# A change to a kernel

A Trainium2 kernel in Tile for eight cores. Each change is traced through the code before it is run; then its result is given, and at the end why.

## The inputs

From the reference program:

~~~python
D_MODEL = 1024
BATCH = 1
SEQ = 256
DEPTH = 2
D_MIX = D_MODEL
GMLP_HEADS = 8
FNET_GROUPS = 8
GMLP_WIDTH = D_MIX // 2
FNET_WIDTH = D_MIX - GMLP_WIDTH
GMLP_HEAD_DIM = GMLP_WIDTH // GMLP_HEADS
FNET_GROUP_DIM = FNET_WIDTH // FNET_GROUPS
CHUNK = 128
IN_COLS = 2 * GMLP_WIDTH + FNET_WIDTH
PEER_HEADS = 8
PEER_KEYS = 128
PEER_EXPERTS = PEER_KEYS * PEER_KEYS
PEER_TOPK = 16
PEER_QDIM = 256
PEER_HALF = PEER_QDIM // 2
PEER_BLOCK = 128
N_MOD = 6
EPS = 1e-6
kernel_name = 'hybrid_gmlp_fnet_peer_adaln'
_drawn_inputs = setup_float32
def setup_float32(seed: int = 0) -> dict:
    key = jax.random.key(0)
    ks = jax.random.split(key, 22)
    def nrm(k, shape, scale):
        return jax.random.normal(k, shape, jnp.float32) * scale
    L, D = DEPTH, D_MODEL
    return {
        'x': nrm(ks[0], (BATCH, SEQ, D), 1.0),
        'c': nrm(ks[1], (BATCH, D), 1.0),
        'mod_w': nrm(ks[2], (L, D, N_MOD * D), D ** -0.5),
        'mod_b': nrm(ks[3], (L, N_MOD * D), 0.02),
        'norm1_g': 1.0 + nrm(ks[4], (L, D), 0.02),
        'w_in': nrm(ks[5], (L, D, IN_COLS), D ** -0.5),
        'gmlp_ws': nrm(ks[6], (L, GMLP_HEADS, CHUNK, CHUNK), CHUNK ** -0.5),
        'gmlp_bs': 1.0 + nrm(ks[7], (L, GMLP_HEADS, CHUNK), 0.02),
        'fnet_w': nrm(ks[8], (L, FNET_GROUPS, FNET_GROUP_DIM, FNET_GROUP_DIM), FNET_GROUP_DIM ** -0.5),
        'fnet_b': nrm(ks[9], (L, FNET_GROUPS, FNET_GROUP_DIM), 0.02),
        'gain_a': 1.0 + nrm(ks[10], (L, GMLP_WIDTH), 0.02),
        'gain_b': 1.0 + nrm(ks[11], (L, FNET_WIDTH), 0.02),
        'w_out': nrm(ks[12], (L, D_MIX, D), D_MIX ** -0.5),
        'norm2_g': 1.0 + nrm(ks[13], (L, D), 0.02),
        'peer_wq': nrm(ks[14], (L, D, PEER_HEADS * PEER_QDIM), D ** -0.5),
        'peer_k1': nrm(ks[15], (L, PEER_HEADS, PEER_KEYS, PEER_HALF), PEER_HALF ** -0.5),
        'peer_k2': nrm(ks[16], (L, PEER_HEADS, PEER_KEYS, PEER_HALF), PEER_HALF ** -0.5),
        'peer_u': nrm(ks[17], (L, PEER_EXPERTS, D), D ** -0.5),
        'peer_v': nrm(ks[18], (L, PEER_EXPERTS, D), PEER_HEADS ** -0.5),
        'final_g': 1.0 + nrm(ks[19], (D,), 0.02),
    }
def setup_float32(seed=0):
    import zlib
    import numpy as np
    out = dict(_drawn_inputs(seed))
    spreads = {}
    factors = {'gmlp_bs': 12.944,
     'gain_a': 10.27,
     'gain_b': 9.858,
     'final_g': 22.987,
     'fnet_b': 2.849,
     'norm2_g': 13.752}
    for name, (base, spread) in spreads.items():
        noise = np.random.default_rng([zlib.crc32(name.encode()), seed]).standard_normal(out[name].shape)
        drawn = base * np.exp(spread * noise) if base else spread * noise
        out[name] = __import__('jax').numpy.asarray(drawn.astype(out[name].dtype))
    for name, factor in factors.items():
        out[name] = (out[name] * factor).astype(out[name].dtype)
    return out
def setup_inputs():
    return {k: jnp.asarray(v).astype(jnp.bfloat16) for k, v in setup_float32(0).items()}
~~~

## The kernel

This version passes the check below. Parts that the changes do not touch are left out, as marked.

~~~python
import math
import numpy as np
from concourse import mybir
import concourse.bass as bass
AF = mybir.ActivationFunctionType
OP = mybir.AluOpType
AX = mybir.AxisListType
BF = mybir.dt.bfloat16
F16 = mybir.dt.float16
F32 = mybir.dt.float32
U16 = mybir.dt.uint16
I32 = mybir.dt.int32
G8 = [list(range(8))]
EPS = 1e-6
def input_shard_spec():
    A = ("core_a", "core_b", "hbm")
    return {
        "gmlp_ws": (None, A, None, None),
        "gmlp_bs": (None, A, None),
        "fnet_w": (None, A, None, None),
        "fnet_b": (None, A, None),
        "peer_wq": (None, None, A),
# ... lines 23 to 27 left out
def _constants():
# ... lines 29 to 33 left out
    a2 = 2 * np.pi * np.outer(d, d) / 64.0
# ... lines 35 to 37 left out
    iota = np.tile(127 - np.arange(128)[None], (128, 1))
# ... lines 39 to 42 left out
BLOCKS = ((0, 2, 16), (2, 8, 5), (8, 16, 1))
NCAND = sum((a1 - a0) * nb for a0, a1, nb in BLOCKS)
def _tags():
    keys = np.tile(127 - np.arange(128), 2)
    pairs = np.concatenate([(255 - (16 * np.arange(a0, a1)[:, None] + np.arange(nb)[None])).ravel()
                            for a0, a1, nb in BLOCKS])
    return np.tile(np.concatenate([keys, pairs])[None], (128, 1)).astype(np.int32)
def kernel(tc, ins, outs):
    nc = tc.nc
    V, S, P, T, SY = nc.vector, nc.scalar, nc.gpsimd, nc.tensor, nc.sync
    E = mybir.EngineType
    cdram = nc.inline_tensor(_constants(), name="kconst")
    tdram = nc.inline_tensor(_tags(), name="ktags")
    SYNC = mybir.DependencyInfo(mybir.DependencyClass.Sync, mybir.DependencyReason.DATA)
    import contextlib
    with contextlib.ExitStack() as es:
        cp = es.enter_context(tc.sbuf_pool(name="cp", bufs=1))
        wk = es.enter_context(tc.sbuf_pool(name="wk", bufs=1))
        stg = es.enter_context(tc.sbuf_pool(name="stg", bufs=8))
        uvp = es.enter_context(tc.sbuf_pool(name="uvp", bufs=16))
        pt = es.enter_context(tc.psum_pool(name="pt", bufs=2))
# ... lines 64 to 66 left out
        def ps(shape, dt=F32, tag="m"):
            pool = {"t": pt, "m": pm, "o": po}[tag]
            return pool.tile(shape, dt, name="ps_" + tag, tag=tag)
        def coll(dst, src, pat, kind):
            with tc.collective(replica_groups=G8, shared_outs=[dst], sems=1) as cc:
                (r,) = cc.sems
                inc = cc.remote_dma_broadcast_einops(dst, src, remote_sem=r, **{kind: pat})
                cc.wait_inc(r, inc, acquire=[dst])
        def warm(n):
            pw = ps([128, 512], F32, "o")
            for _ in range(n):
                T.matmul(pw[:], dmw[:, 0:128], dmw[:], start=True, stop=True)
        paced = []
        def bulk(dst, src, depth=3, after=None):
            d = SY.dma_start(dst, src)
            if after is not None:
                tc.add_manual_dep(d.ins, after.ins.name, SYNC, reason="leave the queues to an exchange")
            if len(paced) >= depth:
                tc.add_manual_dep(d.ins, paced[-depth].ins.name, SYNC, reason="pace weight loads")
            paced.append(d)
        crow = cp.tile([8, 128], BF, name="crow")
        S.dma_start(crow[:], ins["c"][0].rearrange("(c p) -> c p", p=128))
        pida = S.partition_id()
        kc = cp.tile([128, 1536], F16, name="kc")
        SY.dma_start(kc[:, 0:512], cdram[:, 0:512])
        xin = wk.tile([128, 2, 1024], BF, name="xin", tag="at")
        for j in range(2):
            SY.dma_start(xin[:, j, :], ins["x"][0, 128 * j:128 * j + 128, :])
        pid = SY.partition_id()
        dmw = cp.tile([128, 512], BF, name="dmw")
        V.memset(dmw[:], 1.0)
        dmy = cp.tile([128, 4], F32, name="dmy")
        V.memset(dmy[:], 1.0)
        def table(func):
            S.activation(dmy[:, 0:1], dmy[:, 1:2], func)
        mw = [ins["mod_w"][l].rearrange("(c p) n -> p c n", p=128) for l in range(2)]
        wma = wk.tile([128, 8, 256], BF, name="wma", tag="gr", bufs=2)
        S.dma_start(wma[:], mw[0][:, :, bass.ds(pida * 256, 256)])
        table(AF.Gelu)
        id16, iota16, mask16 = kc[:, 0:128], kc[:, 128:256], kc[:, 256:384]
        rev16 = kc[:, 240:256]
        cd16 = kc[0:64, 384:512]
        csn = kc[:, 512:1536].rearrange("p (q c s) -> p q c s", q=2, c=2)
        rowa = cp.tile([28, 128], BF, name="rowa")
        rowb = cp.tile([42, 128], BF, name="rowb")
        P.memset(rowb[:], 0.0)
        P.dma_start(rowa[0:16, :], ins["norm1_g"][:].rearrange("l (c p) -> (l c) p", p=128))
        P.dma_start(rowb[0:16, :], ins["norm2_g"][:].rearrange("l (c p) -> (l c) p", p=128))
        P.dma_start(rowb[16:32, 0:64], ins["gain_a"][:].rearrange("l (c p) -> (l c) p", p=64))
        P.dma_start(rowb[16:32, 64:128], ins["gain_b"][:].rearrange("l (c p) -> (l c) p", p=64))
        P.dma_start(rowb[32:40, :], ins["final_g"][:].rearrange("(c p) -> c p", p=128))
        P.dma_start(rowb[40:42, 64:128], ins["fnet_b"][:].rearrange("l o p -> (l o) p"))
        tags = cp.tile([128, 256 + NCAND], I32, name="tags")
        SY.dma_start(rowa[16:18, :], ins["mod_b"][0, bass.ds(pid * 256, 256)].rearrange("(m p) -> m p", p=128))
        SY.dma_start(rowa[18:22, :], ins["mod_b"][0, bass.ds(pid * 512 + 2048, 512)].rearrange("(m p) -> m p", p=128))
        SY.dma_start(rowa[22:28, :], ins["mod_b"][1, bass.ds(pid * 768, 768)].rearrange("(m p) -> m p", p=128))
        win, wsr, k1r, k2r, fwr, bsr, wq, wout = {}, {}, {}, {}, {}, {}, {}, {}
        def load_small(l):
            win[l] = wk.tile([128, 8, 192], BF, name="win", tag="win")
            for q in (2, 1, 0):
                SY.dma_start(win[l][:, :, q * 64:(q + 1) * 64],
                             ins["w_in"][l].rearrange("(c p) n -> p c n", p=128)[:, :, bass.ds(pid * 64 + q * 512, 64)])
                if q == 2:
                    fwr[l] = cp.tile([64, 64], BF, name=f"fwr{l}")
                    SY.dma_start(fwr[l][:], ins["fnet_w"][l, 0])
            k1r[l] = cp.tile([128, 128], BF, name=f"k1r{l}")
            k2r[l] = cp.tile([128, 128], BF, name=f"k2r{l}")
            wsr[l] = cp.tile([128, 128], BF, name=f"wsr{l}")
            SY.dma_start(wsr[l][:], ins["gmlp_ws"][l, 0])
            bsr[l] = cp.tile([1, 128], BF, name=f"bsr{l}")
            SY.dma_start(bsr[l][:], ins["gmlp_bs"][l])
        def load_k(l):
            SY.dma_start(k1r[l][:], ins["peer_k1"][l, 0])
            SY.dma_start(k2r[l][:], ins["peer_k2"][l, 0])
        def load_q(l):
            wq[l] = wk.tile([128, 8, 256], BF, name="wq", tag="wq")
            for h in range(2):
                bulk(wq[l][:, 4 * h:4 * h + 4, :],
                     ins["peer_wq"][l, 512 * h:512 * h + 512, :].rearrange("(c p) n -> p c n", p=128))
        def load_wout(l):
            wout[l] = wk.tile([128, 8, 1024], BF, name="wout", tag="wout")
            for c in range(0, 1024, 256):
                for h in range(2):
                    bulk(wout[l][64 * h:64 * h + 64, :, c:c + 256],
                         ins["w_out"][l, 512 * h:512 * h + 512, c:c + 256].rearrange("(r p) d -> p r d", p=64), 3 + (l == 0))
        rawu, vv = {}, {}
        def load_u(l, e0=0, e1=16, after=None):
            for e in range(e0, e1):
                raw = stg.tile([128, 1024], BF, name="stg", tag="stg")
                bulk(raw[:], ins["peer_u"][l, e * 128:(e + 1) * 128, :], 3, after if e == e0 else None)
                rawu.setdefault(l, []).append(raw)
        def load_v(l, e0=0, e1=16):
            for e in range(e0, e1):
                t = uvp.tile([128, 1024], BF, name="vv", tag="vv")
                bulk(t[:], ins["peer_v"][l, e * 128:(e + 1) * 128, :])
                vv.setdefault(l, []).append(t)
        wmb, wm1 = [], []
        def load_mod0(after):
            for h in range(2):
                t = wk.tile([128, 4, 512], BF, name="wmb", tag=("w", "gs")[h], bufs=2)
                for q in range(2):
                    bulk(t[:, 2 * q:2 * q + 2], mw[0][:, 4 * h + 2 * q:4 * h + 2 * q + 2, bass.ds(pid * 512 + 2048, 512)],
                         4, None if h or q else after)
                wmb.append(t)
        def load_mod1():
            for k in range(8):
                t = stg.tile([128, 1024], BF, name="stg", tag="stg")
                bulk(t[:, 0:768], mw[1][:, k, bass.ds(pid * 768, 768)])
                wm1.append(t)
        load_small(0)
        SY.dma_start(kc[:, 512:1536], cdram[:, 512:1536])
        xown = cp.tile([32, 1024], BF, name="xown")
        for j in range(2):
            SY.dma_start(xown[16 * j:16 * j + 16, :], ins["x"][0, bass.ds(pid * 16 + 128 * j, 16), :])
        eps = cp.tile([128, 1], F32, name="eps")
        V.memset(eps[:], EPS)
        onb = cp.tile([128, 128], BF, name="onb")
        V.memset(onb[:], 1.0)
        mhalf = cp.tile([128, 2], F32, name="mhalf")
        V.memset(mhalf[:], -0.5)
        idb = cp.tile([128, 128], BF, name="idb")
        V.tensor_copy(idb[:], id16)
        mkb = cp.tile([128, 128], BF, name="mkb")
        V.tensor_copy(mkb[:], mask16)
        iox = cp.tile([128, 128, 8], BF, name="iox")
        P.tensor_copy(iox[:], iota16.unsqueeze(2).to_broadcast([128, 128, 8]))
        warm(6)
        prc = ps([128, 8], BF, "t")
        T.transpose(prc[:], crow[:], idb[0:8, 0:8])
        ccol = cp.tile([128, 8], F32, name="ccol")
        V.tensor_copy(ccol[:], prc[:])
        th = cp.tile([128, 8], F32, name="th")
        S.activation(th[:], ccol[:], AF.Tanh, scale=0.5)
        V.tensor_scalar(th[:], th[:], 0.5, 0.5, OP.mult, OP.add)
        V.tensor_tensor(th[:], th[:], ccol[:], OP.mult)
        sc2 = cp.tile([128, 8, 2], BF, name="sc2")
        V.tensor_copy(sc2[:, :, 0], th[:])
        V.tensor_tensor(sc2[:, :, 1], th[:], sc2[:, :, 0], OP.subtract)
        modlast = []
        def do_mod(name, n, lhs, bias):
            pmod = ps([128, n, 2], F32, "t")
            for m in range(n):
                for k in range(8):
                    T.matmul(pmod[:, m, :], lhs(k, m), sc2[:, k, :], start=(k == 0), stop=(k == 7))
            mo = cp.tile([128, n], F32, name="mo" + name)
            V.tensor_tensor(mo[:], pmod[:, :, 0], bias, OP.add)
            last = V.tensor_tensor(mo[:], mo[:], pmod[:, :, 1], OP.add)
            ma = cp.tile([128, 8, n], F32, name="ma" + name)
            modlast.append(last)
            coll(ma[:], mo[:], "R p f -> S p R f", "repeat")
            return ma[:].rearrange("p r m -> p (r m)")
        def scale1(name, m, g):
            a = cp.tile([128, 8], F32, name=name)
            V.scalar_tensor_tensor(a[:], m, 1.0, g, OP.add, OP.mult)
            return a[:]
        ssq = cp.tile([128, 2], F32, name="ssq")
        junk = wk.tile([128, 2, 1024], BF, name="junk", tag="w", bufs=2)
        r0 = cp.tile([128, 2], F32, name="r0")
        def rstd(dst, src, scale):
            V.tensor_scalar(dst, src, scale, EPS, OP.mult, OP.add)
            P.tensor_tensor(dst, dst, mhalf[:, 0:dst.shape[1]], OP.pow)
        xn = wk.tile([128, 2, 1024], F16, name="xn", tag="gs", bufs=2)
        def x_norm(j):
            S.activation(junk[:, j, :], xin[:, j, :], AF.Square, accum_out=ssq[:, j:j + 1])
            rstd(r0[:, j:j + 1], ssq[:, j:j + 1], 1.0 / 1024)
            return lambda: V.tensor_scalar(xn[:, j, :], xin[:, j, :], r0[:, j:j + 1], None, OP.mult)
        wsT, kT, wfc, uT, prep = {}, {}, {}, {}, {}
        def prep_small(l):
            pmx = ps([64, 2, 64], F32, "t")
            for q in range(2):
                T.matmul(pmx[:, q, :], cd16[:, q * 64:(q + 1) * 64], fwr[l][:], start=True, stop=True)
            mx = cp.tile([64, 128], F16, name=f"mx{l}")
            V.tensor_copy(mx[:], pmx[:].rearrange("p q e -> p (q e)"))
            wfT = wk.tile([64, 8, 128], BF, name="wfT")
            for g in range(2):
                pw = ps([64, 4, 128], BF, "t")
                for k in range(4):
                    T.transpose(pw[:, k, :], win[l][:, 4 * g + k, 128:192], idb[:])
                (V.tensor_copy if g else S.copy)(wfT[:, 4 * g:4 * g + 4], pw[:])
            prep[l] = (wfT, mx)
        def prep_w1(l):
            p1 = ps([128, 128], BF, "t")
            T.transpose(p1[:], wsr[l][:], idb[:])
            w1 = cp.tile([128, 128], BF, name=f"w1{l}")
            V.tensor_copy(w1[:], p1[:])
            wsT[l] = w1[:]
        def prep_small2(l):
            wfT, mx = prep[l]
            wfc[l] = cp.tile([128, 8, 128], F16, name=f"wfc{l}")
            for g in range(2):
                pf = ps([128, 4, 128], F32, "m")
                for k in range(4):
                    T.matmul(pf[:, k, :], wfT[:, g * 4 + k, :], mx[:], start=True, stop=True)
                (V.tensor_copy if g and not l else S.copy)(wfc[l][:, g * 4:g * 4 + 4, :], pf[:])
        def prep_k(l):
            p2 = ps([128, 2, 128], BF, "t")
            for i, src in enumerate((k1r[l], k2r[l])):
                T.transpose(p2[:, i, :], src[:], idb[:])
            w2 = cp.tile([128, 2, 128], BF, name=f"w2{l}")
            V.tensor_copy(w2[:], p2[:])
            kT[l] = (w2[:, 0, :], w2[:, 1, :])
        pend = []
        def u_turn(l, n):
            lst = uT.setdefault(l, [])
            for e in range(len(lst), min(16, len(lst) + n)):
                pu = ps([128, 8, 128], BF, "t")
                for c in range(8):
                    T.transpose(pu[:, c, :], rawu[l][e][:, c * 128:(c + 1) * 128], idb[:])
                lst.append(uvp.tile([128, 8, 128], BF, name="uT", tag="uT"))
                pend.append((lst[-1], pu))
        def u_out(engines):
            for e in engines:
                if pend:
                    t, pu = pend.pop(0)
                    (S.copy if e == "a" else V.tensor_copy)(t[:], pu[:])
        def prep_u(l, n, engines="a"):
            for i in range(n):
                u_turn(l, 1)
                u_out(engines[i % len(engines)])
        def bc(ap, n):
            return ap.unsqueeze(2).to_broadcast([128, 8, n])
        def bct(ap):
            return ap.unsqueeze(1).to_broadcast([128, 8, ap.shape[1]])
        def token_rms(scale, lhs, src, act):
            n = src.shape[2]
            sq = wk.tile([128, 8, 32], BF, name="sq", tag="sq")
            if act:
                for c in range(0, 8, 8 * 16 // n):
                    c1 = c + 8 * 16 // n
                    S.activation(sq[:, c:c1, 0:n], src[:, c:c1], AF.Square)
            else:
                V.tensor_tensor(sq[:, :, 0:n], src, src, OP.mult)
            pss = ps([128, n], F32, "m")
            for c in range(8):
                T.matmul(pss[:], lhs, sq[:, c, 0:n], start=(c == 0), stop=(c == 7))
            rr = wk.tile([128, 32], F32, name="rr", tag="rr", bufs=2)
            S.activation(rr[:, 0:n], pss[:], AF.Abs_reciprocal_sqrt, bias=eps[:], scale=scale)
            return rr[:, 0:n]
        xT = cp.tile([128, 8, 32], F32, name="xT")
        hlast = []
        def norm_mod(hg, a, b, t0, n):
            xv = xT[:, :, t0:t0 + n]
            xa = wk.tile([128, 8, 32], F32, name="xa", tag="xa")
            P.tensor_tensor(xa[:, :, 0:n], xv, bc(a, n), OP.mult)
            rr = token_rms(1.0 / 1024, onb[:], xv, True)
            table(AF.Gelu)
            V.tensor_tensor(xa[:, :, 0:n], xa[:, :, 0:n], bct(rr), OP.mult)
            h = wk.tile([128, 8, 32], F16, name="hown", tag="hown", bufs=2)
            hlast.append(V.tensor_tensor(h[:, :, 0:n], xa[:, :, 0:n], bc(b, n), OP.add))
            coll(hg, h[:, :, 0:n], "R p c t -> S p c R t", "repeat")
        def residual(pout, g, t0=0, n=32, c0=0, nc_=8):
            tmp = wk.tile([128, 8, 32], F32, name="rtmp", tag="rtmp", bufs=2)
            xv = xT[:, c0:c0 + nc_, t0:t0 + n]
            V.tensor_tensor(tmp[:, 0:nc_, 0:n], pout, g.unsqueeze(2).to_broadcast([128, nc_, n]), OP.mult)
            V.tensor_tensor(xv, xv, tmp[:, 0:nc_, 0:n], OP.add)
        def mixer(l, hc, hall, g1, turns, late_mod=None):
            uG = wk.tile([64, 256], F32, name="uG", tag="uG")
            vG = wk.tile([128, 2, 64], F32, name="vG", tag="vG")
            fF = wk.tile([128, 2, 128], F16, name="fF", tag="fF")
            vN = wk.tile([128, 2, 64], F16, name="vN", tag="vN")
            st = wk.tile([128, 2, 6], F32, name="st", tag="st")
            ag = wk.tile([128, 2, 2], F32, name="ag", tag="ag")
            rv = wk.tile([128, 2], F32, name="rv", tag="rv")
            yT = wk.tile([128, 256], F16, name="yT", tag="yT")
            def ychunks(p0, j0, nj):
                return yT[p0:p0 + 64, :].rearrange("p (s j i) -> p j s i", s=8, j=2)[:, j0:j0 + nj]
            def schunks(ap, nj):
                return ap.rearrange("p (j s i) -> p j s i", j=nj, s=8)
            def z(js, gate, late_prep=None):
                j0, nj = js[0], len(js)
                sl = slice(j0, j0 + nj)
                c0, c1 = 128 * j0, 128 * (j0 + nj)
                pv = ps([128, nj, 64], F32, "m")
                pf = ps([128, nj, 128], F32, "m")
                pu = ps([64, 128 * nj], F32, "m")
                for j in js:
                    for k in range(8):
                        T.matmul(pv[:, j - j0, :], hc(k, j), win[l][:, k, 64:128], start=(k == 0), stop=(k == 7))
                S.activation(vG[:, sl], pv[:], AF.Gelu)
                for j in js:
                    V.bn_stats(st[:, j, :], vG[:, j, :])
                for j in js:
                    V.bn_aggr(ag[:, j, :], st[:, j, :])
                rstd(rv[:, sl], ag[:, sl, 1], 1.0)
                def z_u():
                    for k in range(8):
                        T.matmul(pu[:], win[l][:, k, 0:64], hall(k) if nj == 2 else hc(k, j0), start=(k == 0), stop=(k == 7))
                    S.activation(uG[:, c0:c1], pu[:], AF.Gelu)
                def z_f():
                    for j in js:
                        for k in range(8):
                            T.matmul(pf[:, j - j0, :], hc(k, j), wfc[l][:, k, :], start=(k == 0), stop=(k == 7))
                    S.copy(fF[:, sl], pf[:])
                if late_prep:
                    z_u()
                    late_prep()
                    z_f()
                else:
                    z_f()
                    z_u()
                for j in js:
                    V.tensor_scalar(vN[:, j, :], vG[:, j, :], ag[:, j, 0:1], rv[:, j:j + 1], OP.subtract, OP.mult)
                if not gate:
                    return
                if late_prep:
                    spatial()
                    fourier()
                else:
                    fourier()
                    spatial()
            def spatial():
                pa = ps([64, 256], F32, "m")
                for j in range(2):
                    o = pa[:, 128 * j:128 * j + 128]
                    T.matmul(o, onb[0:1, 0:64], bsr[l][:], start=True, stop=False)
                    T.matmul(o, vN[:, j, :], wsT[l], start=False, stop=True)
                V.tensor_tensor(ychunks(0, 0, 2), schunks(pa[:], 2), schunks(uG[:], 2), OP.mult)
            def fourier():
                pb = ps([128, 256], F32, "m")
                i = 0
                for ch in range(2):
                    for q in range(2):
                        T.matmul(pb[64:128, :], fF[:, ch, q * 64:(q + 1) * 64], csn[:, q, ch, :], start=(i == 0), stop=(i == 3))
                        i += 1
                S.activation(ychunks(64, 0, 2), schunks(pb[64:128, :], 2), AF.Identity, bias=fb[l])
                table(AF.Abs_reciprocal_sqrt)
            def rest():
                yr = wk.tile([128, 8, 32], F16, name="yr", tag="yr")
# ... lines 395 to 403 left out
                yg = wk.tile([128, 8, 32], F32, name="yg", tag="yg")
                P.tensor_tensor(yg[:], yr[:], bc(gain[l], 32), OP.mult)
                rr = token_rms(1.0 / 512, mkb[:], yr[:], False)
                yn = wk.tile([128, 8, 32], F16, name="yn", tag="yn")
# ... lines 408 to 424 left out
        def peer(l, a2, b2, g2, fill, plan, look=0, mid=()):
            hg = wk.tile([128, 8, 8, 32], F16, name="hg", tag="hg")
            norm_mod(hg[:], a2, b2, 0, 32)
            def hc(k, j):
                return hg[:, k, :, 16 * j:16 * j + 16]
            def hall(k):
                return hg[:, k].rearrange("p r t -> p (r t)")
# ... lines 432 to 434 left out
            def scores(j, a):
                T.matmul(pk[j][:, a, :], qTs[j][:, a], kT[l][a], start=True, stop=True)
            for j in range(2):
# ... lines 438 to 444 left out
                qT = wk.tile([128, 2, 128], F16, name="qT", tag="qT", bufs=2)
# ... lines 446 to 448 left out
            at = wk.tile([128, 16, 256], BF, name="at", tag="at")
            def dense(g):
                prep_u(l, min(16, 2 * g + 2 + look) - len(uT.setdefault(l, [])))
                pa = ps([128, 2, 256], F32, "m")
                for i in range(2):
                    for k in range(8):
                        T.matmul(pa[:, i, :], uT[l][2 * g + i][:, k, :], hall(k), start=(k == 0), stop=(k == 7))
                S.activation(at[:, 2 * g:2 * g + 2, :], pa[:], AF.Gelu)
            d = {}
            lists = {}
            def top16(dst, src, tmp, n):
                for q in range(n):
                    V.max(dst[q][:, 0:8], src[q])
                for q in range(n):
                    V.match_replace(tmp[q], dst[q][:, 0:8], src[q], -3.0e38)
                for q in range(n):
                    V.max(dst[q][:, 8:16], tmp[q])
            def low(ap):
                return ap.bitcast(U16).rearrange("p (k two) -> p k two", two=2)[:, :, 0]
            sel = {}
            def select_a(j):
                key = wk.tile([128, 2, 128], F32, name="key", tag="key", bufs=2)
                V.scalar_tensor_tensor(key[:].rearrange("p a n -> p (a n)").bitcast(I32),
                                       pk[j][:].rearrange("p a n -> p (a n)").bitcast(I32),
                                       -128, tags[:, 0:256], OP.bitwise_and, OP.bitwise_or)
                tmp = wk.tile([128, 2, 128], F32, name="tkt", tag="tkt", bufs=2)
                v12 = wk.tile([128, 2, 16], F32, name="v12", tag="v12", bufs=2)
                top16([v12[:, a, :] for a in range(2)], [key[:, a, :] for a in range(2)], [tmp[:, a, :] for a in range(2)], 2)
                sel[j] = v12
            def select_b(j):
                v12 = sel[j]
                cand = wk.tile([128, NCAND], F32, name="cand", tag="cand", bufs=2)
# ... lines 481 to 487 left out
                i12 = wk.tile([128, 2, 16], U16, name="i12", tag="i12", bufs=2)
# ... lines 489 to 492 left out
                sc = wk.tile([128, 16], F32, name="sc", tag="sc", bufs=2)
                ctmp = wk.tile([128, NCAND], F32, name="ctmp", tag="ctmp", bufs=2)
                top16([sc], [cand[:]], [ctmp[:]], 1)
                mh = wk.tile([128, 1], F32, name="mh", tag="mh", bufs=2)
                V.tensor_scalar(mh[:], sc[:, 0:1], -0.5, None, OP.mult)
                sel[j] = (sc, mh)
                ab = wk.tile([128, 2, 16], U16, name="ab", tag="ab", bufs=2)
                V.tensor_scalar(ab[:, 0, :], low(sc[:]), 4, 15, OP.logical_shift_right, OP.bitwise_and)
                V.tensor_scalar(ab[:, 1, :], low(sc[:]), 15, None, OP.bitwise_and)
                eq = wk.tile([128, 2, 16, 16], BF, name="eq", tag="eq", bufs=2)
# ... lines 503 to 505 left out
                pr2 = wk.tile([128, 2, 16, 16], BF, name="pr2", tag="pr2", bufs=2)
                V.tensor_tensor(pr2[:], eq[:], i12[:].unsqueeze(2).to_broadcast([128, 2, 16, 16]), OP.mult)
                lst = wk.tile([128, 48], BF, name="lst", tag="lst", bufs=2)
# ... lines 509 to 511 left out
            def tanh(j):
                sc, mh = sel[j]
                d[j] = wk.tile([128, 2, 16], F32, name="d", tag="d", bufs=2)
                S.activation(d[j][:, 0, :], sc[:], AF.Tanh, bias=mh[:], scale=0.5)
            def weights(j):
                lst = lists[j]
                den = wk.tile([128, 1], F32, name="den", tag="den", bufs=2)
                V.tensor_scalar(d[j][:, 1, :], d[j][:, 0, :], -1.0, 1.0, OP.mult, OP.add)
                V.reciprocal(d[j][:, 1, :], d[j][:, 1, :])
                V.scalar_tensor_tensor(d[j][:, 0, :], d[j][:, 0, :], 1.0, d[j][:, 1, :], OP.add, OP.mult, accum_out=den[:])
                V.reciprocal(den[:], den[:])
                V.tensor_scalar(lst[:, 32:48], d[j][:, 0, :], den[:], None, OP.mult)
                lr = wk.tile([16, 3, 8, 16], BF, name="lr", tag="lr", bufs=2)
                coll(lr[:], lst[:].rearrange("p (q k) -> p q k", q=3), "R (S i) q k -> S i q R k", "rearrange")
                lists[j] = lr
            lts = {}
            def columns(j):
                plt = ps([128, 3, 16], BF, "t")
                for q in range(3):
                    T.transpose(plt[:, q, :], lists[j][:, q].rearrange("i r k -> i (r k)"), idb[0:16, 0:16])
                lts[j] = wk.tile([128, 3, 16], BF, name="lt", tag="lt", bufs=2)
                S.copy(lts[j][:], plt[:])
            grs, ohs, gss = {}, {}, {}
            def onehots(j, h):
                def ltb(q):
                    return lts[j][:, q, 8 * h:8 * h + 8].unsqueeze(1).to_broadcast([128, 128, 8])
                o1 = wk.tile([128, 128, 8], BF, name="o1", tag="o1", bufs=4)
                V.tensor_tensor(o1[:], iox[:], ltb(0), OP.is_equal)
                o2 = wk.tile([128, 128, 8], BF, name="o2", tag="o2", bufs=2)
                V.tensor_tensor(o2[:], iox[:], ltb(1), OP.is_equal)
                V.tensor_tensor(o1[:], o1[:], ltb(2), OP.mult)
                ohs[j, h] = (o1, o2)
            def gates(j, h):
                o1, o2 = ohs[j, h]
                if h == 0:
                    gss[j] = wk.tile([128, 128, 16], BF, name="gs", tag="gs", bufs=2)
                gs = gss[j]
                for g in range(2):
                    pg = ps([128, 4, 128], F32, "m")
                    for i in range(4):
                        t = 4 * g + i
                        T.matmul(pg[:, i, :], o2[:, :, t], o1[:, :, t], start=True, stop=True)
                    S.copy(gs[:, :, 8 * h + 4 * g:8 * h + 4 * g + 4].rearrange("p e t -> p t e"), pg[:])
                if h == 1:
                    gr = wk.tile([128, 8, 16, 16], BF, name="gr", tag="gr", bufs=2)
                    coll(gr[:].rearrange("p r e t -> p r (e t)"), gs[:].rearrange("p (s e) t -> p s (e t)", s=8),
                         "R p S f -> S p R f", "rearrange")
                    grs[j] = gr
            ws = {}
            def weigh(j):
                w = wk.tile([128, 16, 8, 16], BF, name="w", tag="w", bufs=2)
                av = at[:].rearrange("p e (r j t) -> p j e r t", j=2, t=16)[:, j]
                gv = grs[j][:].rearrange("p r e t -> p e r t")
                for e in range(0, 16, 4):
                    V.tensor_tensor(w[:, e:e + 4], gv[:, e:e + 4], av[:, e:e + 4], OP.mult)
                ws[j] = w
            sds, rcs, paccs = {}, {}, {}
            def values(j, c):
                if c == 0:
                    sds[j] = wk.tile([128, 8, 8, 16], BF, name="sd", tag="sd", bufs=2)
                sd = sds[j]
                if c % 4 == 0:
                    paccs[j] = ps([128, 4, 128], F32, "o")
                pacc = paccs[j]
                for e in range(16):
                    T.matmul(pacc[:, c % 4, :], vv[l][e][:, c * 128:(c + 1) * 128],
                             ws[j][:, e].rearrange("p r t -> p (r t)"), start=(e == 0), stop=(e == 15))
                if c % 4 == 3:
                    (V.tensor_copy if c == 7 else S.copy)(sd[:, :, c - 3:c + 1, :], pacc[:].rearrange("p c (s t) -> p s c t", t=16))
            def reduce_out(j):
                rcs[j] = wk.tile([128, 8, 128], BF, name="rc", tag="rc", bufs=2)
                coll(rcs[j][:], sds[j][:].rearrange("p s c t -> p s (c t)"), "R p S f -> S p R f", "rearrange")
            def add_out(j):
                psum = ps([128, 128], F32, "m")
                for r in range(8):
                    T.matmul(psum[:], idb[:], rcs[j][:, r, :], start=(r == 0), stop=(r == 7))
                residual(psum[:].rearrange("p (c t) -> p c t", t=16), g2(), 16 * j, 16)
            select_a(0)
            select_b(0)
            steps = {"d": dense, "s": lambda j: [scores(j, a) for a in range(2)], "a": select_a, "b": select_b, "e": tanh, "w": weights, "c": columns, "o": lambda n: onehots(n // 2, n % 2),
                     "g": lambda n: gates(n // 2, n % 2), "W": weigh, "V": lambda n: values(n // 10, n % 10), "R": reduce_out,
                     "A": add_out, "F": fill, "M": lambda n: mid[n](), "T": lambda n: table(AF.Abs_reciprocal_sqrt)}
            for step in plan.split():
                steps[step[0]](int(step[1:]))
        warm(6)
        xn0 = x_norm(0)
        pra = ps([128, 28], BF, "t")
        T.transpose(pra[:], rowa[:], idb[0:28, 0:28])
        cola = cp.tile([128, 28], F32, name="cola")
        V.tensor_copy(cola[:], pra[:])
        n1g = {l: cola[:, 8 * l:8 + 8 * l] for l in range(2)}
        xn0()
        mA = do_mod("a", 2, lambda k, m: wma[:, k, m * 128:(m + 1) * 128], cola[:, 16:18])
        xn1 = x_norm(1)
        load_mod0(modlast[0])
        load_wout(0)
        load_k(0)
        load_u(0, 0, 3)
        load_q(0)
        bulk(tags[:], tdram[:, :])
        load_u(0, 3, 5)
        xn1()
        pxT = [ps([128, 4, 256], F16, "m") for _ in range(2)]
        for j in range(2):
            for c in range(8):
                T.transpose(pxT[c // 4][:, c % 4, j * 128:(j + 1) * 128], xn[:, j, c * 128:(c + 1) * 128], id16)
            warm(2)
        a10 = scale1("a10", mA[:, 8:16], n1g[0])
        hT0 = wk.tile([128, 8, 256], F16, name="hT0", tag="hg")
        for c in range(8):
            src = pxT[c // 4][:, c % 4, :]
            if c < 4:
                V.tensor_scalar(hT0[:, c, :], src, a10[:, c:c + 1], mA[:, c:c + 1], OP.mult, OP.add)
            else:
                S.activation(hT0[:, c, :], src, AF.Identity, bias=mA[:, c:c + 1], scale=a10[:, c:c + 1])
        prep_small(0)
        colb = cp.tile([128, 42], F32, name="colb")
        def prep_0():
            prep_w1(0)
            prep_small2(0)
            prb = ps([128, 42], BF, "t")
            T.transpose(prb[:], rowb[:], idb[0:42, 0:42])
            V.tensor_copy(colb[:], prb[:])
        n2g = {l: colb[:, 8 * l:8 + 8 * l] for l in range(2)}
        gain = {l: colb[:, 16 + 8 * l:24 + 8 * l] for l in range(2)}
        fg = colb[:, 32:40]
        fb = {l: colb[64:128, 40 + l:41 + l] for l in range(2)}
        mods = {}
        def mod_b():
            m = do_mod("b", 4, lambda k, m: wmb[k // 4][:, k % 4, m * 128:(m + 1) * 128], cola[:, 18:22])
            mods[0] = dict(g1=m[:, 0:8], b2=m[:, 8:16], g2=m[:, 24:32], s2=m[:, 16:24])
            pxo = ps([128, 8, 32], BF, "t")
            for c in range(8):
                T.transpose(pxo[:, c, :], xown[:, c * 128:(c + 1) * 128], idb[0:32, 0:32])
            V.tensor_copy(xT[:], pxo[:])
        def mod_1():
            mods["m1"] = do_mod("c", 6, lambda k, m: wm1[k][:, m * 128:(m + 1) * 128], cola[:, 22:28])
        def mod_1b():
            m = mods["m1"]
            mods[1] = dict(b1=m[:, 0:8], g1=m[:, 16:24], b2=m[:, 24:32], g2=m[:, 40:48],
                           a1=scale1("a11", m[:, 8:16], n1g[1]), a2=scale1("a21", m[:, 32:40], n2g[1]))
        def prep_1():
            prep_small(1)
        def prep_1b():
            prep_w1(1)
            prep_small2(1)
        z, rest = mixer(0, lambda k, j: hT0[:, k, 128 * j:128 * j + 128], lambda k: hT0[:, k, :],
                        lambda: mods[0]["g1"], (0, 2), mod_b)
        z((0, 1), True, prep_0)
        rest()
        def fill0(i):
            if i == 1:
                load_u(0, 5, 8, hlast[-1])
                load_v(0, 0, 4)
                load_u(0, 8, 16)
                load_v(0, 4, 16)
                load_small(1)
                load_k(1)
                warm(4)
                prep_u(0, 2, "va")
                prep_k(0)
                load_mod1()
                load_q(1)
                load_wout(1)
                load_u(1)
            else:
                u_turn(1, 2)
        h1 = []
        def h1_early():
            h1.append(wk.tile([128, 2, 8, 8, 16], F16, name="hg", tag="hg"))
            norm_mod(h1[0][:, 0], mods[1]["a1"], mods[1]["b1"], 0, 16)
        mix1 = []
        def z_early():
            mix1.extend(mixer(1, lambda k, j: h1[0][:, j, k].rearrange("p r i -> p (r i)"), None, lambda: mods[1]["g1"], (2, 1)))
            def late():
                prep_1b()
                table(AF.Abs_reciprocal_sqrt)
            mix1[0]((0,), False, late)
        ofs, oalls = [], []
        ob = wk.tile([64, 1024], BF, name="ob", tag="ob")
        def final_norm(j):
            xv = xT[:, :, 16 * j:16 * j + 16]
            xa = wk.tile([128, 8, 16], F32, name="xa", tag="xa")
            P.tensor_tensor(xa[:], xv, bc(fg, 16), OP.mult)
            rr = token_rms(1.0 / 1024, onb[:], xv, True)
            if j:
                warm(3)
            of = wk.tile([128, 8, 16], BF, name="of", tag="of", bufs=2)
            V.tensor_tensor(of[:], xa[:], bct(rr), OP.mult)
            ofs.append(of)
        def final_out(j):
            p0, p1 = 32 * j, 32 * j + 16
            pf = [ps([64, 4, 128], BF, "t") for _ in range(2)]
            for c in range(8):
                T.transpose(pf[c // 4][p0:p1, c % 4, :], ofs[j][:, c, :], idb[:])
            V.tensor_copy(ob[p0:p1, 0:512], pf[0][p0:p1].rearrange("p c d -> p (c d)"))
            S.copy(ob[p0:p1, 512:1024], pf[1][p0:p1].rearrange("p c d -> p (c d)"))
            if not j:
                oalls.append(wk.tile([64, 8, 1024], BF, name="oall", tag="wout"))
            oall = oalls[0][p0:p1]
            coll(oall, ob[p0:p1, :], "R p f -> S p R f", "repeat")
            SY.dma_start(outs[0][0, 128 * j:128 * j + 128, :].rearrange("(r p) d -> p r d", p=16), oall)
        a20 = scale1("a20", mods[0]["s2"], n2g[0])
        peer(0, a20, mods[0]["b2"], lambda: mods[0]["g2"], fill0,
             "d0 s1 e0 w0 d1 a1 b1 d2 d3 c0 e1 o0 w1 o1 d4 g0 d5 c1 g1 d6 o2 o3 d7 W0 g2 g3 T0 V00 V01 V02 V03 W1 V04 V05 V06 M0 V07 R0 "
             "V10 V11 V12 M1 V13 A0 V14 M4 V15 M2 V16 V17 R1 M5 A1 F2", 2,
             (mod_1, mod_1b, prep_1, None, h1_early, z_early))
        load_v(1)
        norm_mod(h1[0][:, 1], mods[1]["a1"], mods[1]["b1"], 16, 16)
        u_out("v")
        u_turn(1, 1)
        u_out("v")
        warm(1)
        def fill1(i):
            if i == 4:
                return warm(5)
            prep_k(1)
            warm(4)
            prep_u(1, 3, "vav")
        mix1[0]((1,), True)
        mix1[1]()
        peer(1, mods[1]["a2"], mods[1]["b2"], lambda: mods[1]["g2"],
             fill1,
             "d0 s1 e0 w0 d1 a1 b1 d2 d3 c0 e1 o0 w1 o1 d4 d5 c1 g0 g1 o2 o3 d6 d7 W0 g2 g3 T0 V00 V01 V02 V03 W1 V04 V05 V06 V07 R0 "
             "V10 V11 A0 V12 M0 V13 M1 V14 V15 V16 V17 R1 F4 A1", 2, (lambda: final_norm(0), lambda: final_out(0)))
        final_norm(1)
        final_out(1)
~~~

## The check

Each version is built for the chip and then run in the instruction-level simulator with its race detector on. The run must end, and the outputs must be finite and agree with the reference within bounds. A version can fail by a data race, a semaphore race, a deadlock, NaN or inf, wrong values, a read of memory that it has not written, or a refusal by the build. The simulator fills memory that was never written with NaN and refuses most reads of bytes that still belong to an earlier tile. Tile gives a tile its slot at its first write; tiles of one tag take their slots in the order in which the code first writes them, while other ready work may be reordered; a deadlock over slots is found when the kernel is built.

## Change 1, to the kernel above

~~~diff
--- before.py
+++ after.py
@@ -119,7 +119,8 @@
         tags = cp.tile([128, 256 + NCAND], I32, name="tags")
         SY.dma_start(rowa[16:18, :], ins["mod_b"][0, bass.ds(pid * 256, 256)].rearrange("(m p) -> m p", p=128))
         SY.dma_start(rowa[18:22, :], ins["mod_b"][0, bass.ds(pid * 512 + 2048, 512)].rearrange("(m p) -> m p", p=128))
-        SY.dma_start(rowa[22:28, :], ins["mod_b"][1, bass.ds(pid * 768, 768)].rearrange("(m p) -> m p", p=128))
+        SY.dma_start(rowa[22:24, :], ins["mod_b"][1, bass.ds(pid * 256, 256)].rearrange("(m p) -> m p", p=128))
+        SY.dma_start(rowa[24:28, :], ins["mod_b"][1, bass.ds(pid * 512 + 2048, 512)].rearrange("(m p) -> m p", p=128))
         win, wsr, k1r, k2r, fwr, bsr, wq, wout = {}, {}, {}, {}, {}, {}, {}, {}
         def load_small(l):
             win[l] = wk.tile([128, 8, 192], BF, name="win", tag="win")
@@ -160,19 +161,19 @@
                 t = uvp.tile([128, 1024], BF, name="vv", tag="vv")
                 bulk(t[:], ins["peer_v"][l, e * 128:(e + 1) * 128, :])
                 vv.setdefault(l, []).append(t)
-        wmb, wm1 = [], []
-        def load_mod0(after):
+        wmb = {0: [], 1: []}
+        def load_mod_b(l, tags_, after=None):
             for h in range(2):
-                t = wk.tile([128, 4, 512], BF, name="wmb", tag=("w", "gs")[h], bufs=2)
+                t = wk.tile([128, 4, 512], BF, name="wmb", tag=tags_[h], bufs=2)
                 for q in range(2):
-                    bulk(t[:, 2 * q:2 * q + 2], mw[0][:, 4 * h + 2 * q:4 * h + 2 * q + 2, bass.ds(pid * 512 + 2048, 512)],
-                         4, None if h or q else after)
-                wmb.append(t)
-        def load_mod1():
-            for k in range(8):
-                t = stg.tile([128, 1024], BF, name="stg", tag="stg")
-                bulk(t[:, 0:768], mw[1][:, k, bass.ds(pid * 768, 768)])
-                wm1.append(t)
+                    bulk(t[:, 2 * q:2 * q + 2], mw[l][:, 4 * h + 2 * q:4 * h + 2 * q + 2, bass.ds(pid * 512 + 2048, 512)],
+                         4 - l, None if h or q else after)
+                wmb[l].append(t)
+        def load_mod_a1():
+            t = wk.tile([128, 8, 256], BF, name="wq", tag="wq")
+            for h in range(2):
+                bulk(t[:, 4 * h:4 * h + 4], mw[1][:, 4 * h:4 * h + 4, bass.ds(pid * 256, 256)])
+            return t
         load_small(0)
         SY.dma_start(kc[:, 512:1536], cdram[:, 512:1536])
         xown = cp.tile([32, 1024], BF, name="xown")
@@ -336,28 +337,34 @@
                 j0, nj = js[0], len(js)
                 sl = slice(j0, j0 + nj)
                 c0, c1 = 128 * j0, 128 * (j0 + nj)
-                pv = ps([128, nj, 64], F32, "m")
-                pf = ps([128, nj, 128], F32, "m")
-                pu = ps([64, 128 * nj], F32, "m")
+                pv = [ps([128, 64], F32, "m") for j in js]
+                ks = (0, 1, 5, 2, 6, 3, 4, 7)
+                for k in ks:
+                    for j in js:
+                        T.matmul(pv[j - j0][:], hc(k, j), win[l][:, k, 64:128], start=(k == ks[0]), stop=(k == ks[-1]))
                 for j in js:
-                    for k in range(8):
-                        T.matmul(pv[:, j - j0, :], hc(k, j), win[l][:, k, 64:128], start=(k == 0), stop=(k == 7))
-                S.activation(vG[:, sl], pv[:], AF.Gelu)
+                    S.activation(vG[:, j], pv[j - j0][:], AF.Gelu)
                 for j in js:
                     V.bn_stats(st[:, j, :], vG[:, j, :])
                 for j in js:
                     V.bn_aggr(ag[:, j, :], st[:, j, :])
                 rstd(rv[:, sl], ag[:, sl, 1], 1.0)
                 def z_u():
+                    pu = ps([64, 128 * nj], F32, "m")
                     for k in range(8):
                         T.matmul(pu[:], win[l][:, k, 0:64], hall(k) if nj == 2 else hc(k, j0), start=(k == 0), stop=(k == 7))
                     S.activation(uG[:, c0:c1], pu[:], AF.Gelu)
                 def z_f():
+                    pf = ps([128, nj, 128], F32, "m")
                     for j in js:
                         for k in range(8):
                             T.matmul(pf[:, j - j0, :], hc(k, j), wfc[l][:, k, :], start=(k == 0), stop=(k == 7))
                     S.copy(fF[:, sl], pf[:])
-                if late_prep:
+                if late_prep and nj == 2:
+                    late_prep()
+                    z_u()
+                    z_f()
+                elif late_prep:
                     z_u()
                     late_prep()
                     z_f()
@@ -576,8 +583,14 @@
                 for e in range(16):
                     T.matmul(pacc[:, c % 4, :], vv[l][e][:, c * 128:(c + 1) * 128],
                              ws[j][:, e].rearrange("p r t -> p (r t)"), start=(e == 0), stop=(e == 15))
-                if c % 4 == 3:
-                    (V.tensor_copy if c == 7 else S.copy)(sd[:, :, c - 3:c + 1, :], pacc[:].rearrange("p c (s t) -> p s c t", t=16))
+                def out(fn, a, b):
+                    fn(sd[:, :, c - c % 4 + a:c - c % 4 + b, :], pacc[:, a:b].rearrange("p c (s t) -> p s c t", t=16))
+                if c == 3:
+                    out(S.copy, 0, 4)
+                elif c == 6:
+                    out(S.copy, 0, 3)
+                elif c == 7:
+                    out(V.tensor_copy, 3, 4)
             def reduce_out(j):
                 rcs[j] = wk.tile([128, 8, 128], BF, name="rc", tag="rc", bufs=2)
                 coll(rcs[j][:], sds[j][:].rearrange("p s c t -> p s (c t)"), "R p S f -> S p R f", "rearrange")
@@ -601,9 +614,9 @@
         V.tensor_copy(cola[:], pra[:])
         n1g = {l: cola[:, 8 * l:8 + 8 * l] for l in range(2)}
         xn0()
+        xn1 = x_norm(1)
         mA = do_mod("a", 2, lambda k, m: wma[:, k, m * 128:(m + 1) * 128], cola[:, 16:18])
-        xn1 = x_norm(1)
-        load_mod0(modlast[0])
+        load_mod_b(0, ("w", "gs"), modlast[0])
         load_wout(0)
         load_k(0)
         load_u(0, 0, 3)
@@ -611,19 +624,20 @@
         bulk(tags[:], tdram[:, :])
         load_u(0, 3, 5)
         xn1()
-        pxT = [ps([128, 4, 256], F16, "m") for _ in range(2)]
+        pxT = [ps([128, 4, 256], F16, "m"), ps([128, 1, 256], F16, "o"), ps([128, 3, 256], F16, "m")]
+        def px(c):
+            return pxT[0][:, c] if c < 4 else pxT[1][:, 0] if c == 4 else pxT[2][:, c - 5]
         for j in range(2):
-            for c in range(8):
-                T.transpose(pxT[c // 4][:, c % 4, j * 128:(j + 1) * 128], xn[:, j, c * 128:(c + 1) * 128], id16)
+            for c in (0, 5, 1, 6, 2, 7, 3, 4):
+                T.transpose(px(c)[:, j * 128:(j + 1) * 128], xn[:, j, c * 128:(c + 1) * 128], id16)
             warm(2)
         a10 = scale1("a10", mA[:, 8:16], n1g[0])
         hT0 = wk.tile([128, 8, 256], F16, name="hT0", tag="hg")
         for c in range(8):
-            src = pxT[c // 4][:, c % 4, :]
-            if c < 4:
-                V.tensor_scalar(hT0[:, c, :], src, a10[:, c:c + 1], mA[:, c:c + 1], OP.mult, OP.add)
+            if c < 5:
+                V.tensor_scalar(hT0[:, c, :], px(c), a10[:, c:c + 1], mA[:, c:c + 1], OP.mult, OP.add)
             else:
-                S.activation(hT0[:, c, :], src, AF.Identity, bias=mA[:, c:c + 1], scale=a10[:, c:c + 1])
+                S.activation(hT0[:, c, :], px(c), AF.Identity, bias=mA[:, c:c + 1], scale=a10[:, c:c + 1])
         prep_small(0)
         colb = cp.tile([128, 42], F32, name="colb")
         def prep_0():
@@ -637,19 +651,25 @@
         fg = colb[:, 32:40]
         fb = {l: colb[64:128, 40 + l:41 + l] for l in range(2)}
         mods = {}
+        def mod_g(l, bias):
+            m = do_mod(f"b{l}", 4, lambda k, m: wmb[l][k // 4][:, k % 4, m * 128:(m + 1) * 128], bias)
+            mods[l] = dict(g1=m[:, 0:8], b2=m[:, 8:16], g2=m[:, 24:32], s2=m[:, 16:24])
         def mod_b():
-            m = do_mod("b", 4, lambda k, m: wmb[k // 4][:, k % 4, m * 128:(m + 1) * 128], cola[:, 18:22])
-            mods[0] = dict(g1=m[:, 0:8], b2=m[:, 8:16], g2=m[:, 24:32], s2=m[:, 16:24])
+            mod_g(0, cola[:, 18:22])
             pxo = ps([128, 8, 32], BF, "t")
             for c in range(8):
                 T.transpose(pxo[:, c, :], xown[:, c * 128:(c + 1) * 128], idb[0:32, 0:32])
             V.tensor_copy(xT[:], pxo[:])
+        wma1 = []
+        def loads_1():
+            load_mod_b(1, ("gs", "gs"))
+        def loads_1b():
+            load_q(1)
+            load_u(1)
         def mod_1():
-            mods["m1"] = do_mod("c", 6, lambda k, m: wm1[k][:, m * 128:(m + 1) * 128], cola[:, 22:28])
+            mods["a1"] = do_mod("a1", 2, lambda k, m: wma1[0][:, k, m * 128:(m + 1) * 128], cola[:, 22:24])
         def mod_1b():
-            m = mods["m1"]
-            mods[1] = dict(b1=m[:, 0:8], g1=m[:, 16:24], b2=m[:, 24:32], g2=m[:, 40:48],
-                           a1=scale1("a11", m[:, 8:16], n1g[1]), a2=scale1("a21", m[:, 32:40], n2g[1]))
+            mods["a11"] = scale1("a11", mods["a1"][:, 8:16], n1g[1])
         def prep_1():
             prep_small(1)
         def prep_1b():
@@ -670,16 +690,15 @@
                 warm(4)
                 prep_u(0, 2, "va")
                 prep_k(0)
-                load_mod1()
-                load_q(1)
+                wma1.append(load_mod_a1())
                 load_wout(1)
-                load_u(1)
             else:
                 u_turn(1, 2)
+                warm(3)
         h1 = []
         def h1_early():
             h1.append(wk.tile([128, 2, 8, 8, 16], F16, name="hg", tag="hg"))
-            norm_mod(h1[0][:, 0], mods[1]["a1"], mods[1]["b1"], 0, 16)
+            norm_mod(h1[0][:, 0], mods["a11"], mods["a1"][:, 0:8], 0, 16)
         mix1 = []
         def z_early():
             mix1.extend(mixer(1, lambda k, j: h1[0][:, j, k].rearrange("p r i -> p (r i)"), None, lambda: mods[1]["g1"], (2, 1)))
@@ -691,21 +710,24 @@
         ob = wk.tile([64, 1024], BF, name="ob", tag="ob")
         def final_norm(j):
             xv = xT[:, :, 16 * j:16 * j + 16]
-            xa = wk.tile([128, 8, 16], F32, name="xa", tag="xa")
-            P.tensor_tensor(xa[:], xv, bc(fg, 16), OP.mult)
-            rr = token_rms(1.0 / 1024, onb[:], xv, True)
-            if j:
-                warm(3)
             of = wk.tile([128, 8, 16], BF, name="of", tag="of", bufs=2)
-            V.tensor_tensor(of[:], xa[:], bct(rr), OP.mult)
-            ofs.append(of)
+            V.tensor_tensor(of[:], xv, bc(fg, 16), OP.mult)
+            sq = wk.tile([128, 8, 32], BF, name="sq", tag="sq")
+            S.activation(sq[:, :, 0:16], xv, AF.Square)
+            ofs.append((of, sq))
         def final_out(j):
+            of, sq = ofs[j]
             p0, p1 = 32 * j, 32 * j + 16
+            pss = ps([64, 1], F32, "m")
+            for c in range(8):
+                T.matmul(pss[p0:p1, :], sq[:, c, 0:16], onb[:, 0:1], start=(c == 0), stop=(c == 7))
+            rr = wk.tile([64, 1], F32, name="rrf", tag="rrf", bufs=2)
+            S.activation(rr[p0:p1, :], pss[p0:p1, :], AF.Abs_reciprocal_sqrt, bias=eps[p0:p1, :], scale=1.0 / 1024)
             pf = [ps([64, 4, 128], BF, "t") for _ in range(2)]
             for c in range(8):
-                T.transpose(pf[c // 4][p0:p1, c % 4, :], ofs[j][:, c, :], idb[:])
-            V.tensor_copy(ob[p0:p1, 0:512], pf[0][p0:p1].rearrange("p c d -> p (c d)"))
-            S.copy(ob[p0:p1, 512:1024], pf[1][p0:p1].rearrange("p c d -> p (c d)"))
+                T.transpose(pf[c // 4][p0:p1, c % 4, :], of[:, c, :], idb[:])
+            V.tensor_scalar(ob[p0:p1, 0:512], pf[0][p0:p1].rearrange("p c d -> p (c d)"), rr[p0:p1, :], None, OP.mult)
+            S.activation(ob[p0:p1, 512:1024], pf[1][p0:p1].rearrange("p c d -> p (c d)"), AF.Copy, scale=rr[p0:p1, :])
             if not j:
                 oalls.append(wk.tile([64, 8, 1024], BF, name="oall", tag="wout"))
             oall = oalls[0][p0:p1]
@@ -713,14 +735,15 @@
             SY.dma_start(outs[0][0, 128 * j:128 * j + 128, :].rearrange("(r p) d -> p r d", p=16), oall)
         a20 = scale1("a20", mods[0]["s2"], n2g[0])
         peer(0, a20, mods[0]["b2"], lambda: mods[0]["g2"], fill0,
-             "d0 s1 e0 w0 d1 a1 b1 d2 d3 c0 e1 o0 w1 o1 d4 g0 d5 c1 g1 d6 o2 o3 d7 W0 g2 g3 T0 V00 V01 V02 V03 W1 V04 V05 V06 M0 V07 R0 "
+             "d0 s1 e0 w0 d1 a1 b1 d2 d3 c0 e1 o0 w1 o1 d4 g0 d5 c1 g1 d6 o2 o3 d7 W0 g2 g3 M3 T0 V00 V01 V02 V03 W1 V04 V05 V06 M0 M6 V07 R0 "
              "V10 V11 V12 M1 V13 A0 V14 M4 V15 M2 V16 V17 R1 M5 A1 F2", 2,
-             (mod_1, mod_1b, prep_1, None, h1_early, z_early))
+             (mod_1, mod_1b, prep_1, loads_1, h1_early, z_early, loads_1b))
         load_v(1)
-        norm_mod(h1[0][:, 1], mods[1]["a1"], mods[1]["b1"], 16, 16)
+        norm_mod(h1[0][:, 1], mods["a11"], mods["a1"][:, 0:8], 16, 16)
+        u_out("v")
+        mod_g(1, cola[:, 24:28])
         u_out("v")
         u_turn(1, 1)
-        u_out("v")
         warm(1)
         def fill1(i):
             if i == 4:
@@ -730,7 +753,8 @@
             prep_u(1, 3, "vav")
         mix1[0]((1,), True)
         mix1[1]()
-        peer(1, mods[1]["a2"], mods[1]["b2"], lambda: mods[1]["g2"],
+        a21 = scale1("a21", mods[1]["s2"], n2g[1])
+        peer(1, a21, mods[1]["b2"], lambda: mods[1]["g2"],
              fill1,
              "d0 s1 e0 w0 d1 a1 b1 d2 d3 c0 e1 o0 w1 o1 d4 d5 c1 g0 g1 o2 o3 d6 d7 W0 g2 g3 T0 V00 V01 V02 V03 W1 V04 V05 V06 V07 R0 "
              "V10 V11 A0 V12 M0 V13 M1 V14 V15 V16 V17 R1 F4 A1", 2, (lambda: final_norm(0), lambda: final_out(0)))
~~~

### Trace

1. Hunks in order.
 - `rowa[22:28]` is loaded by two DMAs, into rows 22:24 and 24:28, from other `mod_b` columns.
 - `load_mod0`/`load_mod1` become `load_mod_b(l, tags_)` (tags "w"/"gs") and `load_mod_a1` (tag "wq"); the eight "stg" tiles go.
 - `z`: one "m" PSUM tile of V per chunk, k order `ks`, `pu`/`pf` made later, and `late_prep` first when nj is 2.
 - `values`: `pacc` is drained at c 3, 6 and 7.
 - `x_norm(1)` moves ahead of `do_mod`; `pxT` becomes three tiles (m, o, m); hT0 is split 5/3.
 - `mod_g`, `loads_1`, `loads_1b` and new `mod_1`, `mod_1b`; `fill0` loses loads and gains `warm(3)`.
 - `final_norm`/`final_out`: the scale moves after the transpose; new tag "rrf".
 - Plan gains M3 and M6; `mod_g(1)` after peer 0; `a21` before peer 1.

2. Modulation layout. Core r loads `mw[1]` columns 256r to 256r+255, two chunks, and `ma` reads as `p (r m)`, so chunk index is 2r+m: 0:8 is the shift and 8:16 the scale. Bias rows 22:24 come from `pid * 256`, the same columns. For the other four vectors the start is `pid*512 + 2048`, chunk 4r+m: 0:8 g1, 8:16 b2, 16:24 s2, 24:32 g2. The old layer-1 indices 16:24, 24:32, 32:40, 40:48 are these plus 16. The bias is `cola[:, 24:28]`, rows 24:28. Rows 22 to 27 are all written before `T.transpose(pra[:], rowa[:], ...)`. The mapping agrees.

3. Who writes each new name first? `wma1.append(load_mod_a1())` is in `fill0(1)`. The call of fill(1) is in left-out lines of peer; the old `load_mod1()` sat in the same branch and fed the same M0. `mods["a1"]` is set at M0, `mods["a11"]` at M1, and M4 reads both after M1 in the plan. `mods[1]` is set by `mod_g(1)` after peer 0. Could mixer 1 need `mods[1]["g1"]` at M5? It receives a lambda; mixer 0 likewise gets `lambda: mods[0]["g1"]` while `mods[0]` is filled only by `late_mod`. The printed part of `z` never calls g1. `mix1[1]()` and `a21` come after `mod_g(1)`. The mid tuple has seven entries, so M6 is `loads_1b` and M3 is `loads_1`.

4. Tag "wq", one slot: wq[0], wma1, wq[1]. wma1 waits for the query matmuls of peer 0, as wq[1] formerly did at that spot. `load_q(1)` runs at M6, after M0's matmuls have been traced, so its wait is for earlier work. Sizes are equal: 8*256*2 = 4096 bytes per partition.

5. Tag "gs", two slots: xn, wmb[0][1], gss[0], gss[1], wmb[1][0], wmb[1][1], then peer 1's gss. M3 follows g3, so both gss of peer 0 were first written earlier, and their release needs only their gather. wmb[1] is released by `mod_g(1)`, before peer 1's gates. Every tile is 4096 bytes. Tag "w" keeps junk, wmb[0][0], then ws. No tile waits on a later tile's first write.

6. Sync queue order at layer 1: wma1, wout, wmb[1], wq, u, v. Could a blocked load stop one needed sooner? `load_u(1)` has 16 tiles for eight "stg" slots; tile 8 waits for transposes in F2 or later. wmb[1], wq and wout stand before it, and small and k loads are earlier still. `load_v(1)` behind it is needed only by V of peer 1, after all the `prep_u`. The pacing edge `paced[-depth]` only points backwards. No cycle.

7. `z` with nj = 2: k runs 0,1,5,2,6,3,4,7, a permutation of 0..7, start on 0 and stop on 7. The two chunks' groups are open together; would one `start` clear the other's written bits? Each chunk has its own tile, and two live PSUM tiles never share a bank, while the Trainium skill's PSUM page makes the cleared region one bank by the written quadrants. `vG[:, j]` and `pv` are both [128, 64]. For js = (1,), `pv[j - j0]` is pv[0]. `prep_0` writes `wfc[0]` before `z_f` reads it; the closures' `ps` calls take slots at first write.

8. pxT: c 0..3 in the first, c 4 in "o", c 5..7 in the third at index c-5. Tile sizes are 2048, 512 and 1536 bytes, one bank each. `warm(2)` between the j passes asks for another "o" tile; po's count is on a left-out line. If it were one, the warm tile would wait for the hT0 read of c = 4, which needs the j = 1 transpose. Does that transpose need the warm matmul? By its data it does not: it writes an existing slot and reads xn. By data, no tile of tag "o" is needed to release pxT[1]. With more than one slot the warm tile would not wait for that read, and no cycle arises.

9. `values`: at c = 6, base 4, `sd[:, :, 4:7]` takes `pacc[:, 0:3]`; at c = 7, `sd[:, :, 7:8]` takes `pacc[:, 3:4]`. At c = 3 all of 0:4. Each of the eight is copied once. The question is the ScalarE read at c = 6 against c = 7's matmuls in the same bank. The PSUM page says that such overlap raises a collision, but Tile serializes same-bank accesses of two engines within a tensor, so the matmul waits for the copy. Its `start` clears bits, not data. M0 between uses "t" PSUM. The ScalarE and VectorE copies are also separated by that matmul.

10. Tag "t", two slots: F2's `u_turn(1, 2)` leaves pu0 and pu1 pending. `u_out("v")` releases pu0, `mod_g(1)` takes pmod, `u_out` releases pu1, `u_turn` takes pu2. pu0's copy needs a uT slot freed by peer 0's dense, already done. At the end one entry is pending, as before the change.

11. Final: `of` = x*g; `sq` = x² for 0:16. In `final_out`, lhsT is `sq[:, c, 0:16]` and rhs `onb[:, 0:1]`, so the output is [16, 1] at partitions 0 or 32: legal column tiles, eight terms over 1024 features. `rr[p0:p1]` is written there only and read there only, on tokens' partitions, matching the transposed `pf`. The single "sq" slot: nothing calls `token_rms` between M0 and M1 of peer 1; final_norm(1) follows final_out(0). `AF.Copy` with a pointer scale is func(scale*in) on ScalarE, PSUM in, SBUF out; per-partition pointer scale is stated for ACTIVATE. `of` is bf16 before scaling, one additional rounding of about 2^-9. VectorE has one PSUM input and an F32 pointer scalar.

12. `x_norm(1)` earlier reads xin and writes junk half 1 and ssq column 1; no tile order changes. cp: the old mo/ma pair of 24 + 192 bytes of data becomes 8 + 64 + 16 + 128, the same 216 before each tile is padded to 32 bytes. rrf adds 4-byte rows in two slots; names `moa1`, `maa1`, `mob0`, `mob1` are distinct.

13. Weighing: no step leaves a wait without a producer, an unwritten read or a shifted index. The riskiest new access is the c = 6 copy beside c = 7's matmuls in one bank, closed by Tile's same-bank ordering; next is the "o" tile across `warm`, closed if po has more than one slot. The builder's acceptance of `AF.Copy` with a pointer scale and the extra rounding are the residual doubts. The forecast is a pass.

Verdict before the run: it passes the check (chance of passing: 83 in 100).

### Result

The version passed the check.

## Why change 1 passed

A near version deadlocked:

~~~text
concourse.bass_interp.DeadlockException: Deadlock detected!
Tile ps_t_1168 (needed by I-1169, InstMatmult from kernel.py::538) is waiting for a slot of tag 't' of pool 'pt' (bufs=2); all of that tag's slots are held by ps_t_1128, ps_t_1139.
Tile gs_1115 (needed by I-1121, InstTensorCopy from kernel.py::561) is waiting for a slot of tag 'gs' (without tag= or offset=, a tile's tag is its name) of pool 'wk' (bufs=2); all of that tag's slots are held by wmb_746, wmb_749.
[cut]
~~~

From that version to this one:

~~~diff
--- before.py
+++ after.py
@@ -171,5 +171,5 @@
                 wmb[l].append(t)
         def load_mod_a1():
-            t = wk.tile([128, 8, 256], BF, name="wma", tag="gr", bufs=2)
+            t = wk.tile([128, 8, 256], BF, name="wq", tag="wq")
             for h in range(2):
                 bulk(t[:, 4 * h:4 * h + 4], mw[1][:, 4 * h:4 * h + 4, bass.ds(pid * 256, 256)])
@@ -662,4 +662,9 @@
             V.tensor_copy(xT[:], pxo[:])
         wma1 = []
+        def loads_1():
+            load_mod_b(1, ("gs", "gs"))
+        def loads_1b():
+            load_q(1)
+            load_u(1)
         def mod_1():
             mods["a1"] = do_mod("a1", 2, lambda k, m: wma1[0][:, k, m * 128:(m + 1) * 128], cola[:, 22:24])
@@ -686,9 +691,6 @@
                 prep_u(0, 2, "va")
                 prep_k(0)
-                load_q(1)
+                wma1.append(load_mod_a1())
                 load_wout(1)
-                wma1.append(load_mod_a1())
-                load_mod_b(1, ("gs", "gs"))
-                load_u(1)
             else:
                 u_turn(1, 2)
@@ -734,7 +736,7 @@
         a20 = scale1("a20", mods[0]["s2"], n2g[0])
         peer(0, a20, mods[0]["b2"], lambda: mods[0]["g2"], fill0,
-             "d0 s1 e0 w0 d1 a1 b1 d2 d3 c0 e1 o0 w1 o1 d4 g0 d5 c1 g1 d6 o2 o3 d7 W0 g2 g3 T0 V00 V01 V02 V03 W1 V04 V05 V06 M0 V07 R0 "
+             "d0 s1 e0 w0 d1 a1 b1 d2 d3 c0 e1 o0 w1 o1 d4 g0 d5 c1 g1 d6 o2 o3 d7 W0 g2 g3 M3 T0 V00 V01 V02 V03 W1 V04 V05 V06 M0 M6 V07 R0 "
              "V10 V11 V12 M1 V13 A0 V14 M4 V15 M2 V16 V17 R1 M5 A1 F2", 2,
-             (mod_1, mod_1b, prep_1, None, h1_early, z_early))
+             (mod_1, mod_1b, prep_1, loads_1, h1_early, z_early, loads_1b))
         load_v(1)
         norm_mod(h1[0][:, 1], mods["a11"], mods["a1"][:, 0:8], 16, 16)
~~~

The place most likely to break was the two-slot tag "gs". Layer 1's `wmb` tiles are new users of it, and `gates` takes `gss[0]` and `gss[1]` from the same two slots.

The deciding rule: tiles of one tag are first written in code order, as The check states, and a slot comes free only after its tile's last accessor. The readers of `wmb[1]` are the matmuls of `mod_g(1)`, traced after peer 0.

In the near version `load_mod_b(1, ("gs", "gs"))` stood in `fill0`, ahead of peer 0's gates. Its message names the holders: `gs_1115` waits for tag 'gs', "held by wmb_746, wmb_749". Those two could be released only by `mod_g(1)`, which lies beyond the gates. `mod_g(1)` could not run ahead of them: its `pmod` is a later tile of tag 't' than `ps_t_1168`, which is itself waiting. The 't' line names that tile and its two holders, not what keeps them; that it follows from the same stall is only likely, since the message is cut.

Here `g2 g3 M3` puts `loads_1` after `g3`. Both `gs` tiles of peer 0 are then written first and need only their gather to be released, and `mod_g(1)` precedes peer 1's gates. M6 likewise puts `load_q(1)` after M0, whose matmuls read `wma1`, now in the one "wq" slot.

On a chip. No chip run of this version is shown, and a pass in the simulator leaves that open.

The trace in hindsight. Step 5 decided it: the "gs" order xn, `wmb[0][1]`, two gss, two `wmb[1]`, with `mod_g(1)` before peer 1's gates. Step 4 closes the "wq" order.

Step 11's "nothing calls `token_rms` between M0 and M1 of peer 1" holds: `sq` of `final_norm(0)` is read at M1, and V13 alone lies between. 

Step 3 rested on a left-out line for the call of `fill(1)`, step 8 left po's count open and argued the case of one slot, and the g1 use lies in left-out lines of mixer. The pass settles for the simulator `AF.Copy` with a pointer scale and the added bf16 rounding.

To carry over. When a load is given a tag that a later stage also uses, list that tag's tiles in first-write order and check that no tile's last reader depends on, or must come behind, the tile that must reuse its slot.
